# A change to a kernel

A Trainium2 kernel in raw Bass. Each change is traced through the code before it is run; then its result is given, and at the end why.

## The inputs

From the reference program:

~~~python
D_MODEL = 1024
BATCH = 1
SEQ = 256
DEPTH = 2
HEAD_DIM = 64
MEM_DIM = D_MODEL // 4
MEM_HEADS = MEM_DIM // HEAD_DIM
MEM_LEN = 256
FOX_DIM = D_MODEL - MEM_DIM
FOX_HEADS = FOX_DIM // HEAD_DIM
CONV_DIM = D_MODEL - MEM_DIM
CONV_WIDTH = 31
Q_BLOCK = 128
D_FF = ((8 * D_MODEL // 3 + 127) // 128) * 128
N_EXPERTS = 8
TOP_K = 2
EXPERT_FF = 7 * D_MODEL // 2
EXPERT_BLOCK = 128
N_FOX = (DEPTH + 1) // 2
N_CONV = DEPTH // 2
EPS = 1e-6
NEG_INF = -1e30
DEPTH_2 = 1
CHUNK = 64
N_DIFF_HEADS = 4
N_SB_HEADS = 8
DIFF_WIDTH = N_DIFF_HEADS * 2 * HEAD_DIM
SB_WIDTH = N_SB_HEADS * HEAD_DIM
MIX_WIDTH = DIFF_WIDTH + SB_WIDTH
IN_WIDTH = 3 * MIX_WIDTH
D_FF_2 = 4 * D_MODEL
ROPE_THETA = 10000.0
NORM_EPS = 1e-6
N_MOD = 6
_drawn_inputs = setup_inputs
def setup_inputs(seed=0):
    out = dict(first_inputs(seed))
    for name, value in second_inputs(seed + 1).items():
        if name != "x":
            out[name + "_2"] = value
    return out
def setup_inputs(seed=0):
    import zlib
    import numpy as np
    out = dict(_drawn_inputs(seed))
    spreads = {}
    factors = {'norm_mix': 3.631,
     'norm_mem': 8.0,
     'g_mq': 8.0,
     'g_mk': 8.0,
     'fox_g_q': 8.0,
     'fox_g_k': 7.895,
     'conv_b_in': 3.987,
     'conv_dw_b': 3.052,
     'conv_ln_g': 4.541,
     'conv_ln_b': 5.178,
     'ada_b_2': 3.416,
     'mix_norm_g_2': 8.0,
     'lambda_q1_2': 8.0,
     'lambda_k1_2': 8.0,
     'lambda_k2_2': 8.0,
     'diff_subln_g_2': 158.892,
     'ffn_norm_g_2': 18.603,
     'final_norm_g_2': 23.795}
    for name, (base, spread) in spreads.items():
        noise = np.random.default_rng([zlib.crc32(name.encode()), seed]).standard_normal(out[name].shape)
        drawn = base * np.exp(spread * noise) if base else spread * noise
        out[name] = __import__('jax').numpy.asarray(drawn.astype(out[name].dtype))
    for name, factor in factors.items():
        out[name] = (out[name] * factor).astype(out[name].dtype)
    return out
~~~

## The kernel

This version passes the check below. Parts that the changes do not touch are left out, as marked.

~~~python
from contextlib import ExitStack
import numpy as np
import concourse.bass as bass
from concourse import mybir
F32 = mybir.dt.float32
F32R = mybir.dt.float32r
I32 = mybir.dt.int32
U32 = mybir.dt.uint32
ALU = mybir.AluOpType
ACT = mybir.ActivationFunctionType
AX_X = mybir.AxisListType.X
P = 128
D = 1024
KT = D // P
T = 256
TT = T // P
# ... lines 17 to 20 left out
MEM = MEM_HEADS * HD
# ... lines 22 to 44 left out
    return max(n for n, (chunk, _) in enumerate(order) if chunk == c) + 1
# ... lines 46 to 53 left out
MAXBLK = E + EXTRA
# ... lines 55 to 62 left out
C_ID, C_HEAD, C_ONES = 0, P, 2 * P
C_EPS = 3 * P
C_ROT = C_EPS + 1
# ... lines 66 to 117 left out
FF0_CH = FF0 // T
FF2_CH = FF2 // T
# ... lines 120 to 140 left out
UNITS_A = (["mk0", "mv0", "mq0"] + [f"{w}{j}" for j in range(3) for w in ("fq", "fk", "fv")]
           + [f"fo{j}" for j in range(4)] + FF0_ORDER + ["mk1", "mv1", "mq1"] + CI_ORDER
           + [f"co{j}" for j in range(4)])
UNITS_B = ([f"{w}{j}" for j in range(2) for w in ("sq", "sk", "sv")] + [f"{w}{j}" for w in ("dk", "dq", "dv")
           for j in range(2)] + [f"wo{j}" for j in range(4)]
           + ffn_order(FF2_CH, ("a",), "b"))
UNITS = UNITS_A + UNITS_B
NUMBER = {name: n for n, name in enumerate(UNITS)}
SPLIT = [name for name in UNITS if not name.startswith("ada")]
POS = {name: p for p, name in enumerate(SPLIT)}
# ... lines 151 to 158 left out
POS0 = len([name for name in UNITS_A if name in POS])
MOE_ORDER = [(name[0], int(name[1:]), half) for name in ffn_order(MOE_CH, ("g", "u"), "d") for half in range(2)]
MOE_UNITS = len(MOE_ORDER)
ACT_TURN = MOE_ORDER.index(("d", 0, 0))
assert MOE_UNITS % RAW == 0 and MOE_UNITS % SPL == 0
MOE_USES = {6: ["T0", "T2", "T4", "T6", "G1"], 7: ["T1", "T3", "T5", "G0"]}
MOE_BANK = {use: (b, len(uses), j) for b, uses in MOE_USES.items() for j, use in enumerate(uses)}
class Sessions:
    def __init__(self):
        self.fills, self.drains, self.at = [0] * 8, [0] * 8, {}
    def add(self, name, bank, own_signal=False, own_drain=False):
        assert name not in self.at, name
        self.at[name] = (bank, self.fills[bank] + 1, self.drains[bank])
        if not own_drain:
            self.drains[bank] += 1
        if not own_signal:
            self.fills[bank] += 1
def build(nc, x_dram, mem_dram, c_dram, cst_dram, cols_dram, main_dram, moe_dram, out):
    ctx = ExitStack()
    with ctx:
# ... lines 179 to 181 left out
        def sem(name):
            if name not in sems:
                sems[name] = ctx.enter_context(nc.semaphore(name))
            return sems[name]
# ... lines 186 to 192 left out
        hT = sb("hT", [P, KT, T])
        big = sb("big", [P, 8192])
        sqz = sb("sqz", [P, 2048])
# ... lines 196 to 218 left out
        kept = sb("kept", [P, 2, TT])
# ... lines 220 to 235 left out
        def cc(at, n=P):
            return cst[:, at:at + n]
        ident, headones, ones, rot = cc(C_ID), cc(C_HEAD), cc(C_ONES), cc(C_ROT)
# ... lines 239 to 241 left out
        def view(at, a, b, base=None):
# ... lines 243 to 255 left out
        mv1 = view(6400, TT, MEM)
# ... lines 257 to 259 left out
        y_tok = big[:, 2048:3072]
# ... lines 261 to 263 left out
        y_kept = y_got[0]
        sq4 = big[:, 5888:7936]
        sel = view(5120, TT, CAP)
        scat = big[:, 5376:5376 + T]
# ... lines 268 to 293 left out
        ps = ctx.enter_context(nc.psum_tensor("ps", [P, 8, 512], F32))
# ... lines 295 to 299 left out
        S = Sessions()
# ... lines 301 to 317 left out
        def add_maps(kinds):
            first = len(maps)
# ... lines 320 to 386 left out
        S.add("mcum", 5)
# ... lines 388 to 398 stand in the diff
        ROT_AT = {14: 0, 17: 1, 19: 2, 21: 3}
# ... lines 400 to 442 left out
        def bank(name):
            return ps[:, S.at[name][0], :]
        def claim(pe, name):
            b, _, k = S.at[name]
            if k:
                pe.wait_ge(sem(f"drained{b}"), k)
        def wait_filled(eng, name):
            b, k, _ = S.at[name]
            eng.wait_ge(sem(f"filled{b}"), k)
        def wait_drained(eng, name):
            b, _, k = S.at[name]
            eng.wait_ge(sem(f"drained{b}"), k + 1)
        def filled(name):
            return sem(f"filled{S.at[name][0]}")
# ... lines 457 to 462 stand in the diff
            eng.wait_ge(sem("unit_done"), past_moe(POS[name] + 1, nb))
        def wait_loaded(eng, n, nb=None):
            turns = 16 * (n // RAW + 1)
            eng.wait_ge(sem(f"ring_loaded{n % RAW}"), turns if nb is None else nb * (16 * MOE_UNITS // RAW) + turns)
        RAW_STREAM = {name: r for r, name in enumerate(
            ("mem0", "x", "ffn0", "mem1", "mix1", "ffn1", "mix2", "ffn2", "final"))}
        SPLIT_STREAM = {name: s for s, name in enumerate(("mem0", "x", "ffn0", "mem1", "mix1", "mix2", "ffn2"))}
        def wait_raw(eng, name, k=KT - 1):
            eng.wait_ge(sem("norm_raw"), KT * RAW_STREAM[name] + k + 1)
        def wait_hi(eng, name, k=KT - 1):
            eng.wait_ge(sem("norm_hi"), KT * SPLIT_STREAM[name] + k + 1)
        POOL_TILES = {"mem0": 0, "x": 0, "ffn0": 0, "mem1": KT, "mix1": 0, "mix2": 0, "ffn2": 0}
        def wait_lo(eng, name, k=None):
            before = list(POOL_TILES)[:SPLIT_STREAM[name]]
            by_pool, mine = sum(POOL_TILES[b] for b in before), POOL_TILES[name]
            if mine and (k is None or k < mine):
                eng.wait_ge(sem("norm_lo_pool"), by_pool + (mine if k is None else k + 1))
            if mine < KT and (k is None or k >= mine):
                eng.wait_ge(sem("norm_lo_dve"), KT * len(before) - by_pool + (KT if k is None else k + 1) - mine)
        block = ctx.enter_context(nc.Block())
        @block.sync
        def _(sp):
            def load(n, nb=None):
# ... lines 486 to 493 left out
                src = main_dram[n:n + 1, :, :].rearrange("a p f -> p (a f)")
                sp.dma_start(raw[:, n % RAW, :], src).then_inc(sem(f"ring_loaded{n % RAW}"), 16)
            def load_expert(j, e):
                s = (U0 + j) % RAW
                src = moe_dram[e, j:j + 1, :, :].rearrange("a b p f -> p (a b f)")
# ... lines 499 to 517 left out
            for j in range(MOE_UNITS):
                sp.wait_ge(sem("lo_ready"), POS0 + j - RAW + 1)
                load_expert(j, slice(0, 1))
                if j == 20:
                    sp.wait_ge(sem("x_scattered"), 16 * 2 * TT)
                    sp.dma_start(x_blk, x_rows[1:2, :, :].rearrange("a p f -> p (a f)")).then_inc(sem("x_loaded"), 16)
            sp.wait_ge(sem("moe_plan"), 2)
            nb = sp.value_load(nbt[0:1, 0:1], min_val=E, max_val=MAXBLK)
            last = sp.value_load(nbt[0:1, 1:2], min_val=E - 1, max_val=MAXBLK - 1)
            with sp.Fori(0, last) as i:
                e = sp.value_load(etab[0:1, bass.ds(i + 1, 1)], min_val=0, max_val=E - 1)
                for j in range(MOE_UNITS):
                    sp.wait_ge(sem("lo_ready"), i * MOE_UNITS + POS0 + MOE_UNITS + j - RAW + 1)
                    load_expert(j, bass.ds(e, 1))
                    if j == 12:
                        sp.wait_ge(sem("moe_y"), i * 2 + 3)
                        sp.dma_start(y_rows[bass.ds(i, 1), :, :].rearrange("a p f -> p (a f)"),
                                     y_tok).then_inc(sem("y_stored"), 16)
                    if j == 20:
                        b, per, use = MOE_BANK["G1"]
                        sp.wait_ge(sem(f"moe_filled{b}"), i * per + use + 1)
                        sp.dma_start(x_blk, x_rows[bass.ds(i + 2, 1), :, :].rearrange("a p f -> p (a f)")).then_inc(
# ... lines 540 to 551 stand in the diff
                pool.memset(keys[:, :, :], 0.0).then_inc(sem(name), 1)
            def subtract_hi(name, src=normed):
                for k in range(POOL_TILES[name]):
                    wait_hi(pool, name, k)
                    pool.tensor_tensor(xl[:, k, :], src[:, k, :], xh[:, k, :].bitcast(F32),
# ... lines 557 to 610 left out
            pool.memset(y_tok[:, 0:1], 0.0).then_inc(sem("moe_y"), 1)
            pool.memset(marks[:, 0:1], 0.0).then_inc(sem("y_stored"), 1)
# ... lines 613 to 631 left out
            last = pool.value_load(nbt[0:1, 1:2], min_val=E - 1, max_val=MAXBLK - 1)
            pool.wait_ge(sem("x_scattered"), 16 * 2 * TT)
            pool.wait_ge(sem("moe_kept"), 2)
            pool.wait_ge(sem("y_stored"), last * 16 + 1)
# ... lines 636 to 650 left out
                                   ALU.add).then_inc(sem("y_kept"), 1)
# ... lines 652 to 670 left out
        def _(act):
# ... lines 672 to 676 left out
            def split_hi(p, nb=None):
                n = NUMBER[SPLIT[p]]
                wait_loaded(act, n, nb)
                if p >= SPL:
                    wait_done(act, SPLIT[p - SPL], nb)
                act.activation(wh[:, p % SPL, :], raw[:, n % RAW, :], ACT.Copy).then_inc(sem("hi_ready"), 1)
            def split_after(name, nb=None):
                p = POS[name] + SPL
                if p >= len(SPLIT):
                    return
                if nb is None and p >= POS0:
                    wait_loaded(act, U0 + p - POS0)
                    wait_done(act, name)
                    act.activation(wh[:, p % SPL, :], raw[:, (U0 + p - POS0) % RAW, :],
                                   ACT.Copy).then_inc(sem("hi_ready"), 1)
                else:
                    split_hi(p, nb)
            def square(src, dst, j):
                act.activation(dst[:, 512 * j:512 * j + 512], pair_of(src, j), ACT.Square).then_inc(sem("norm_sq"), 1)
# ... lines 696 to 708 left out
            def norm_hi(name, src=normed):
                for k in range(KT):
                    wait_raw(act, name, k)
                    act.activation(xh[:, k, :], src[:, k, :], ACT.Copy).then_inc(sem("norm_hi"), 1)
            def norm_hi_shifted(name, at):
                for k in range(KT):
                    wait_raw(act, name, k)
                    act.activation(xh[:, k, :], normed[:, k, :], ACT.Identity,
                                   bias=mod[:, at + k:at + k + 1]).then_inc(sem("norm_hi"), 1)
# ... lines 718 to 814 left out
            def attention(rng, meanwhile=None, before=None):
                n, a0 = len(rng), rng[0]
                for i in range(n + PV_LAG + 1):
# ... lines 818 to 839 left out
                                       ACT.Copy).then_inc(sem("mix_hi"), 1)
                    if meanwhile:
# ... lines 842 to 855 stand in the diff
                wait_drained(act, name)
                act.activation(ah[:, c % 2, :], sg[:, c % 2, :], ACT.Copy).then_inc(sem("hid_hi"), 1)
            for name in ffn_order(FF0_CH, ("g", "u"), "d"):
# ... lines 859 to 867 left out
                if name == f"u{FF0_CH - 1}":
                    norm_hi("mem1")
            wait_lo(act, "mem1")
            warm(ACT.Sqrt)
            for j in range(4):
# ... lines 873 to 880 stand in the diff
            values_out("mv1", mv1)
# ... lines 882 to 884 left out
            def diagonals(first, last):
                for n in range(first, last):
# ... lines 887 to 962 left out
            act.wait_ge(sem("rms"), BY_TOKEN.index(4) + 1)
# ... lines 964 to 971 left out
                act.activation(four_of(xgh, j), bank(f"gather{j}"), ACT.Copy).then_inc(sem("gather_hi"), 1)
# ... lines 973 to 979 stand in the diff
                    act.wait_ge(sem("unit_done"), past(MOE_UNITS) + POS0 + j + 1)
                    act.activation(wh[:, p % SPL, :], raw[:, n % RAW, :], ACT.Copy).then_inc(sem("hi_ready"), 1)
                def turned_hi(c):
                    b, per, use = MOE_BANK[f"T{c}"]
                    act.wait_ge(sem(f"moe_filled{b}"), past(per) + use + 1)
                    act.activation(ah[:, c % 2, :], ps[:, b, :], ACT.Copy).then_inc(sem("moe_hid_hi"), 1)
                for j in range(first, end):
                    kind, c, half = MOE_ORDER[j]
                    if kind == "g" and half == 1:
                        act.wait_ge(sem("unit_done"), past(MOE_UNITS) + POS0 + j + 1)
# ... lines 990 to 996 stand in the diff
                        b, per, use = MOE_BANK[f"G{half}"]
                        act.wait_ge(sem(f"moe_filled{b}"), past(per) + use + 1)
                        act.activation(four_of(xgh, half), ps[:, b, :], ACT.Copy).then_inc(sem("gather_hi"), 1)
            def block_out(past):
                act.wait_ge(sem("y_stored"), past(16) + 1)
                for g in range(2):
                    act.activation(y_tok[:, 512 * g:512 * g + 512], ps[:, 4 + g, :],
                                   ACT.Copy).then_inc(sem("moe_y"), 1)
            block_units(0, ACT_TURN, lambda per: 0)
            with act.Fori(0, last) as i:
                warm(ACT.Silu)
                block_units(ACT_TURN, MOE_UNITS, lambda per: i * per)
# ... lines 1009 to 1015 stand in the diff
                wait_drained(act, f"scat{j}")
# ... lines 1017 to 1022 stand in the diff
                if kind == "sq":
                    wait_done(act, name, nb)
                    act.activation(pair_of(qT, 2 + j), bank(name), ACT.Copy, scale=SCALE).then_inc(drained(name), 1)
                elif kind == "sk":
                    wait_done(act, name, nb)
                    src = bank(name).rearrange("p (a b) -> p a b", a=2)
                    act.activation(kz[0:HD, 8 + 4 * j:12 + 4 * j:2, :], src[0:HD, :, :], ACT.Copy)
                    act.activation(kz[HD:P, 9 + 4 * j:12 + 4 * j:2, :], src[HD:P, :, :],
# ... lines 1031 to 1095 left out
            sub_sd(3)
            sub_hi(2)
# ... lines 1098 to 1111 stand in the diff
                if name[0] == "a":
                    hidden_hi(c, name)
            warm(ACT.Sqrt)
            for j in range(4):
                wait_drained(act, f"down2_{j}")
                square(hT, sqz, j)
            norm_sd_by_token(7)
        @block.tensor
        def _(pe):
# ... lines 1121 to 1126 left out
            def weights(name, k, nb=None):
                pe.wait_ge(sem("lo_ready"), past_moe(POS[name] + 1, nb))
                s = POS[name] % SPL
                return [w[:, s, :].rearrange("p (k n) -> p k n", k=k) for w in (wh, wl)]
            def turn(name, pieces):
                claim(pe, name)
                for at, src in pieces:
                    ins = pe.transpose(bank(name)[:, at:at + P], src, ident)
                ins.then_inc(filled(name), 1)
            def norm_sum(k, src=sqz):
                claim(pe, f"nsum{k}")
                for j in range(KT):
                    if j % 2 == 0:
# ... lines 1140 to 1157 stand in the diff
                pe.wait_ge(sem("rms"), BY_TOKEN.index(k) + 1)
                claim(pe, f"nrms{k}")
                for t in range(TT):
                    ins = pe.transpose(bank(f"nrms{k}")[:, P * t:P * t + P], rcol[:, t:t + 1].broadcast_to([P, P]), ident)
                ins.then_inc(filled(f"nrms{k}"), 1)
                if idle:
                    keep_running(idle, 12)
            def head_sum(k):
# ... lines 1166 to 1172 left out
                ins.then_inc(filled(f"qsum{k}"), 1)
# ... lines 1174 to 1182 left out
            def by_channels(name, nb=None, ready=None, half_done=None):
# ... lines 1184 to 1194 left out
                ins.then_inc(sem("unit_done"), 1)
            def arriving(stream):
                return lambda k: wait_lo(pe, stream, k)
            def by_tokens(name, nb=None, half_done=None):
                h, l = weights(name, KT, nb)
                claim(pe, name)
                for t in range(TT):
                    for k in range(KT):
                        c = slice(P * t, P * t + P)
                        ins = exact(bank(name)[:, T * t:T * t + T], (xh[:, k, c], xl[:, k, c]), (h[:, k, :], l[:, k, :]),
                                    k == 0, k == KT - 1)
                    if half_done and t == 0:
                        half_done()
                ins.then_inc(sem("unit_done"), 1)
            def by_heads(name, w, n, stream):
                claim(pe, name)
                for k in range(KT):
# ... lines 1212 to 1218 stand in the diff
                h, l = weights(name, 2, nb)
                pe.wait_ge(sem("hid_lo"), count)
                a = [t[:, c % 2, :].rearrange("p (k n) -> p k n", k=2) for t in (ah, al)]
                for o in range(KT):
                    for k in range(2):
                        n = slice(P * o, P * o + P)
# ... lines 1225 to 1230 stand in the diff
                for _ in range(n):
                    pe.transpose(bank(name)[:, 0:P], ident, ident)
            claim(pe, "idle_start")
            pe.wait_ge(sem("idle_tile"), 1)
            for _ in range(20):
                mm(bank("idle_start")[:, 0:P], idle_tile, idle_tile, start=True, stop=True)
            pe.wait_ge(sem("ld_cst"), 16)
            norm_sum(0)
# ... lines 1239 to 1243 left out
            mm(bank("lam")[:, 0:2], ones, lam[:, 0:2], start=True, stop=True).then_inc(filled("lam"), 1)
# ... lines 1245 to 1303 left out
                    ins.then_inc(sem("unit_done"), 1)
# ... lines 1305 to 1339 left out
            def attention(rng, meanwhile=None):
                n, a0 = len(rng), rng[0]
                for i in range(n + PV_LAG):
# ... lines 1343 to 1356 left out
                    if 0 <= i - PV_LAG < n:
# ... lines 1358 to 1365 left out
                        last = m["kind"] != "diff" or a % 2 == 1
                        mm(o[:, 0:T], m["v"][0], pT[:, 0:T], start=not second, stop=False, skip_group_check=True)
                        if m["kind"] == "mem":
                            ins = mm(o[:, 0:T], m["v"][1], pT[:, T:2 * T], start=False, stop=last,
                                     skip_group_check=True)
                        else:
                            ins = mm(o[:, P:T], m["v"][1], pT[:, T:T + P], start=False, stop=last,
                                     skip_group_check=True)
# ... lines 1374 to 1377 left out
            for name in ffn_order(FF0_CH, ("g", "u"), "d"):
                c = int(name[1:])
                if name[0] == "d":
# ... lines 1381 to 1389 stand in the diff
                by_channels(name)
# ... lines 1391 to 1395 left out
            def convolve(first, last):
                for n in range(first, last):
# ... lines 1398 to 1407 left out
            def co_part(name, k0, outs, rows=None):
                h, l = weights(name, 2)
                first, last = name == "co0", name == "co3"
# ... lines 1411 to 1419 left out
            def lnvar(cs):
                for c in cs:
                    pe.wait_ge(sem("ln_sq"), c + 1)
                    ins = mm(bank("lnvar")[:, 0:T], ones, sqz[:, T * c:T * c + T], start=(c == 0), stop=(c == CT - 1),
                             skip_group_check=True)
# ... lines 1425 to 1451 left out
                ins.then_inc(sem("unit_done"), 1)
# ... lines 1453 to 1455 left out
                pe.wait_ge(sem("norm_sq"), 4 * k + j + 1)
# ... lines 1457 to 1460 left out
            def router_pair(j):
# ... lines 1462 to 1465 left out
                for k in (2 * j, 2 * j + 1):
                    ins = mm(bank("router")[0:E, 0:T], router_w[:, k, :], hT[:, k, :], start=(k == 0), stop=(k == KT - 1),
                             skip_group_check=True)
# ... lines 1469 to 1493 left out
            mm(b[:, 2 * E:3 * E], ones, M[:, E:2 * E], start=False, stop=True,
               skip_group_check=True).then_inc(filled("mcum"), 1)
            def gather(psum, j):
                for c in range(4):
                    for t in range(TT):
                        ins = mm(psum[:, CAP * c:CAP * c + CAP], z_tok[:, t, P * (4 * j + c):P * (4 * j + c) + P],
# ... lines 1500 to 1504 left out
            for j in range(2):
                claim(pe, f"gather{j}")
# ... lines 1507 to 1525 stand in the diff
                def unit(j, k):
                    p = POS0 + j
                    pe.wait_ge(sem("lo_ready"), i * MOE_UNITS + p + 1)
                    return [w[:, p % SPL, :].rearrange("p (k n) -> p k n", k=k) for w in (wh, wl)]
                def spare(use):
                    b, per, at = MOE_BANK[use]
                    pe.wait_ge(sem(f"moe_drained{b}"), i * per + at + 1)
                    return ps[:, b, :], sem(f"moe_filled{b}")
                def spare_drained(use):
                    b, per, at = MOE_BANK[use]
                    pe.wait_ge(sem(f"moe_drained{b}"), i * per + at + 2)
                def turned(c):
                    pe.wait_ge(sem("moe_prod"), i * MOE_CH + c + 1)
                    psum, done = spare(f"T{c}")
# ... lines 1540 to 1542 left out
                def next_rows(g):
                    psum, done = spare(f"G{g}")
# ... lines 1545 to 1548 left out
                for j, (kind, c, half) in enumerate(MOE_ORDER):
# ... lines 1550 to 1564 left out
                                pe.wait_ge(sem("moe_y"), i * 2 + 1)
# ... lines 1566 to 1574 left out
                    ins.then_inc(sem("unit_done"), 1)
                    if (kind, half) == ("g", 1) and c >= 1:
                        turned(c - 1)
                    if (kind, c) == ("d", MOE_CH - 2):
                        if half == 0:
                            turned(MOE_CH - 1)
                            pe.wait_ge(sem("x_loaded"), i * 16 + 16)
                        next_rows(half)
            for b in (6, 7):
                pe.wait_ge(sem(f"moe_drained{b}"), nb * len(MOE_USES[b]) + 1)
            pe.wait_ge(sem("last_sel"), 1)
# ... lines 1586 to 1598 stand in the diff
                    wait_drained(pe, name)
                for i in pair(g):
                    s, k, q = bank(f"sbs{i}"), kz[:, 8 + i, :], qT[:, 4 + i // 2, :]
                    claim(pe, f"sbs{i}")
                    mm(s[:, 0:T], k[:, 0:P], q, start=True, stop=True)
                    mm(s[:, T:T + P], k[:, P:T], q[:, P:T], start=True, stop=True).then_inc(filled(f"sbs{i}"), 1)
            def sb_suffix(g):
                for i in pair(g):
# ... lines 1607 to 1611 left out
                    mm(x[:, T:T + P], sufx, m[:, T:T + P], start=True, stop=True,
                       skip_group_check=True).then_inc(filled(f"sbx{i}"), 1)
            def sb_out(g):
                wait_drained(pe, f"sv{g // 2}")
                claim(pe, f"sbo{g}")
                for i in pair(g):
# ... lines 1618 to 1621 left out
                    mm(o[:, P:T], v[1], sb_a[:, i % 2, T:T + P], start=False, stop=True,
                       skip_group_check=True).then_inc(sem("sb_pv"), 1)
# ... lines 1624 to 1693 left out
            wo_part("wo2", SB_ROWS, (1,), first=True)
            sub_spread(3)
            for name in ("wo0", "wo1", "wo2"):
                wo_part(name, DIFF_ROWS).then_inc(sem("unit_done"), 1)
            wo_part("wo3", (*SB_ROWS, *DIFF_ROWS), first=True).then_inc(sem("unit_done"), 1)
            norm_sum_by_token(6, "idle_ffn2")
# ... lines 1700 to 1706 stand in the diff
        @block.vector
        def _(dve):
# ... lines 1709 to 1720 left out
            def split_lo(p, nb=None):
                n = NUMBER[SPLIT[p]]
                dve.wait_ge(sem("hi_ready"), past_moe(p + 1, nb))
                rest(wl[:, p % SPL, :], raw[:, n % RAW, :], wh[:, p % SPL, :]).then_inc(sem("lo_ready"), 1)
            def split_after(name, nb=None):
                p = POS[name] + SPL
                if p >= len(SPLIT):
                    return
                if nb is None and p >= POS0:
                    dve.wait_ge(sem("hi_ready"), p + 1)
                    rest(wl[:, p % SPL, :], raw[:, (U0 + p - POS0) % RAW, :],
                         wh[:, p % SPL, :]).then_inc(sem("lo_ready"), 1)
                else:
                    split_lo(p, nb)
# ... lines 1735 to 1886 left out
            def attention(rng, meanwhile=None, beside=None):
                n, a0 = len(rng), rng[0]
                for i in range(n + PV_LAG + 1):
# ... lines 1890 to 1918 left out
                    if 0 <= i - PV_LAG - 1 < n and (i - PV_LAG - 1) % 2 == 1:
# ... lines 1920 to 1924 left out
                        else:
                            dve.wait_ge(sem("mix_hi"), g + 1)
# ... lines 1927 to 1941 stand in the diff
            def modulation(j):
# ... lines 1943 to 1951 left out
            for name in ffn_order(FF0_CH, ("g", "u"), "d"):
# ... lines 1953 to 1958 left out
                n = NUMBER[SPLIT[POS[name] + SPL]] + 1
                while UNITS[n] not in POS:
                    modulation(int(UNITS[n][3:]))
                    n += 1
                if name == "g1":
                    dve.wait_ge(sem("ld_mem1"), 16)
                    wait_lo(dve, "ffn0")
                    norm_raw(mem1, gains(V_MEM + 8), rn_mem[:, :])
# ... lines 1967 to 1972 stand in the diff
            link(V.tensor_tensor(mod[:, :], mod[:, :], cols[:, V_ADA:V_ADA + 48], ALU.add))
# ... lines 1974 to 2117 left out
            V.tensor_scalar(klast[:, :, :], kcol[:, :, :], pexp[:, 9:10], None, ALU.subtract).then_inc(sem("moe_last"), 1)
            for j in range(2):
# ... lines 2120 to 2126 stand in the diff
            V.tensor_copy(yidx[:, :, :], kfl[:, :, :]).then_inc(sem("moe_kept"), 1)
            dve.wait_ge(sem("moe_plan"), 2)
            nb = dve.value_load(nbt[0:1, 0:1], min_val=E, max_val=MAXBLK)
            with dve.Fori(0, nb) as i:
                def split_next(j):
                    n, p = U0 + j + SPL, POS0 + j + SPL
                    dve.wait_ge(sem("hi_ready"), i * MOE_UNITS + p + 1)
                    rest(wl[:, p % SPL, :], raw[:, n % RAW, :], wh[:, p % SPL, :]).then_inc(sem("lo_ready"), 1)
                def turned_lo(c):
# ... lines 2136 to 2141 stand in the diff
                        dve.wait_ge(sem("moe_silu"), i * MOE_CH + c + 1)
                        V.tensor_tensor(sg[:, c % 2, :], sg[:, c % 2, :], ps[:, 2 * (c % 2) + 1, :],
# ... lines 2144 to 2150 stand in the diff
                        b = MOE_BANK[f"G{half}"][0]
                        dve.wait_ge(sem("gather_hi"), i * 2 + 2 + half + 1)
                        rest(four_of(xgl, half), ps[:, b, :], four_of(xgh, half)).then_inc(sem(f"moe_drained{b}"), 1)
# ... lines 2154 to 2164 stand in the diff
            def rope(r):
                j = r % 2
# ... lines 2167 to 2274 left out
            def gated_residual(name, j, at):
                for t in range(2):
                    o = 2 * j + t
# ... lines 2278 to 2288 stand in the diff
            for name in ffn_order(FF2_CH, ("a",), "b"):
                c = int(name[1:])
                if name[0] == "a":
                    wait_done(dve, name, nb)
                    if c >= 2:
                        dve.wait_ge(sem("hid_lo"), FF0_CH + c - 1)
# ... lines 2295 to 2303 stand in the diff
def units_by_columns(w):
    return w.reshape(KT, P, -1, T).transpose(2, 1, 0, 3).reshape(-1, P, UW)
def units_by_rows(w):
    return w.reshape(-1, 2, P, D).transpose(0, 2, 1, 3).reshape(-1, P, UW)
def main_units(A):
    fox, kv, win = A["fox_w_in"][0], A["w_mem_kv"], A["w_in_2"][0]
    by_name = {}
    def put(prefixes, units):
        per = len(units) // len(prefixes)
# ... lines 2313 to 2336 left out
    for j, (kind, c, half) in enumerate(MOE_ORDER):
# ... lines 2338 to 2350 left out
    for at, name in ((V_MIX, "norm_mix"), (V_MEM, "norm_mem"), (V_FFN, "norm_ffn"), (V_CB, "conv_b_in"),
                     (V_DWB, "conv_dw_b"), (V_LNG, "conv_ln_g"), (V_LNB, "conv_ln_b"), (V_MIX2, "mix_norm_g_2"),
                     (V_FFN2, "ffn_norm_g_2"), (V_FIN2, "final_norm_g_2"), (V_SUB, "diff_subln_g_2"),
                     (V_ADA, "ada_b_2"), (V_TAP, "conv_dw")):
        put(at, A[name])
    for at, name in ((V_FGQ, "fox_g_q"), (V_FGK, "fox_g_k"), (V_GMQ, "g_mq"), (V_GMK, "g_mk")):
# ... lines 2357 to 2382 left out
~~~

## The check

Each version is built for the chip and then run in the instruction-level simulator with its race detector on. The run must end, and the outputs must be finite and agree with the reference within bounds. A version can fail by a data race, a semaphore race, a deadlock, NaN or inf, wrong values, a read of memory that it has not written, or a refusal by the build. The simulator fills memory that was never written with NaN and refuses most reads of bytes that still belong to an earlier tile.

## Change 1, to the kernel above

~~~diff
--- before.py
+++ after.py
@@ -388,11 +388,13 @@
         for j in range(2):
             S.add(f"gather{j}", MOE_BANK[f"G{j}"][0], own_drain=True)
         before_moe = list(S.drains)
+        S.add("scatT", 1)
         for j in range(4):
-            S.add(f"scat{j}", (6, 7, 4, 5)[j])
-        S.add("scatT", 1)
-        S.add("nsum5", 0)
-        S.add("nrms5", 0, own_drain=True)
+            S.add(f"kept{j}", (2, 3, 6, 7)[j])
+        for j in range(4):
+            S.add(f"scat{j}", (0, 4, 5, 1)[j])
+        S.add("nsum5", 2)
+        S.add("nrms5", 2, own_drain=True)
         S.add("idle_mix2", 7, own_signal=True, own_drain=True)
         ROPED = ("dk0", "dk1", "dq0", "dq1")
         WIN = UNITS_B[:12]
@@ -457,6 +459,14 @@
         def drained(name):
             return sem(f"drained{S.at[name][0]}")
         BY_TOKEN = (2, 4, 5, 6, 7)
+        SQ_ADDS = [(2, 1), (2, 2), (3, 1), (3, 2), (3, 3), (6, 1), (6, 2), (7, 1)]
+        SUM_PAIRS = {2: (0, 3), 5: (0, 1, 2, 3), 6: (0, 3), 7: (0, 2, 3)}
+        def squares_in(eng, k, j):
+            added = [n for n, (norm, _) in enumerate(SQ_ADDS) if norm == k]
+            if j == 0 and added:
+                eng.wait_ge(sem("sq_added"), added[-1] + 1)
+            else:
+                eng.wait_ge(sem("norm_sq"), 4 * k + j + 1)
         def past_moe(count, nb):
             return count if nb is None else nb * MOE_UNITS + count
         def wait_done(eng, name, nb=None):
@@ -540,12 +550,10 @@
                             sem("x_loaded"), 16)
             for n in range(U0, len(UNITS)):
                 load(n, nb)
-            for half in range(2):
-                k = KT // 2 * half
-                wait_raw(sp, "final", k + KT // 2 - 1)
-                sp.dma_start(out[:, T * k:T * (k + KT // 2)],
-                             sqz[:, T * k:T * (k + KT // 2)]).then_inc(sem("stored"), 16)
-            sp.wait_ge(sem("stored"), 32)
+            for k in range(0, KT, 2):
+                wait_raw(sp, "final", k + 1)
+                sp.dma_start(out[:, T * k:T * (k + 2)], sqz[:, T * k:T * (k + 2)]).then_inc(sem("stored"), 16)
+            sp.wait_ge(sem("stored"), 16 * KT // 2)
         @block.gpsimd
         def _(pool):
             def zero_keys(keys, name):
@@ -842,14 +850,16 @@
                         meanwhile(i)
             split_after("fo0")
             warm(ACT.Sqrt)
-            for j in range(4):
+            split_after("fo1")
+            for j in range(3):
                 wait_drained(act, f"fo{j}")
                 square(hT, sqz, j)
-                if 0 < j < 3:
-                    split_after(f"fo{j}")
+            split_after("fo2")
+            wait_drained(act, "fo3")
+            square(hT, sqz, 3)
             norm_sd_by_token(2)
+            norm_hi("ffn0")
             split_after("fo3")
-            norm_hi("ffn0")
             act.wait_ge(sem("ld_c"), 16)
             act.activation(c_row, c_row, ACT.Silu).then_inc(sem("c_ready"), 1)
             def hidden_hi(c, name):
@@ -873,8 +883,8 @@
                 wait_drained(act, f"down0_{j}")
                 square(hT, sqz, j)
             qk_square(8)
+            split_after("mk1")
             norm_sd(3, rn)
-            split_after("mk1")
             wait_done(act, "mv1")
             norm_hi("mix1")
             split_after("mv1")
@@ -973,7 +983,7 @@
             act.wait_ge(sem("moe_plan"), 2)
             nb = act.value_load(nbt[0:1, 0:1], min_val=E, max_val=MAXBLK)
             last = act.value_load(nbt[0:1, 1:2], min_val=E - 1, max_val=MAXBLK - 1)
-            def block_units(first, end, past):
+            def block_units(first, end, past, beyond=True):
                 def split_next(j):
                     n, p = U0 + j + SPL, POS0 + j + SPL
                     act.wait_ge(sem(f"ring_loaded{n % RAW}"), past(16 * MOE_UNITS // RAW) + 16 * (n // RAW + 1))
@@ -990,7 +1000,8 @@
                         act.activation(sg[:, c % 2, :], ps[:, 2 * (c % 2), :], ACT.Silu).then_inc(sem("moe_silu"), 1)
                     if (kind, c, half) == ("d", MOE_CH - 2, 0):
                         turned_hi(MOE_CH - 1)
-                    split_next(j)
+                    if beyond or j < MOE_UNITS - 1:
+                        split_next(j)
                     if kind == "g" and half == 1 and c >= 1:
                         turned_hi(c - 1)
                     if (kind, c) == ("d", MOE_CH - 2):
@@ -1009,7 +1020,8 @@
                 block_units(0, 3, lambda per: i * per + per)
                 block_out(lambda per: i * per)
                 block_units(3, ACT_TURN, lambda per: i * per + per)
-            block_units(ACT_TURN, MOE_UNITS, lambda per: last * per)
+            block_units(ACT_TURN, MOE_UNITS, lambda per: last * per, beyond=False)
+            act.wait_ge(sem("unit_done"), last * MOE_UNITS + POS0 + MOE_UNITS)
             block_out(lambda per: last * per)
             warm(ACT.Sqrt)
             for j in range(4):
@@ -1017,6 +1029,7 @@
                 square(hT, sqz, j)
             norm_sd_by_token(5)
             norm_hi_shifted("mix2", 0)
+            split_hi(POS[UNITS_B[2]], nb)
             act.wait_ge(sem("keys_zeroed"), 2)
             def taken(name):
                 kind, j = name[:2], int(name[2])
@@ -1098,14 +1111,19 @@
             sub_hi(3)
             wait_done(act, "wo0", nb)
             split_after("wo0", nb)
-            for j in range(4):
+            wait_drained(act, "wo0")
+            square(hT, sqz, 0)
+            wait_done(act, "wo1", nb)
+            split_after("wo1", nb)
+            for j in (1, 2):
                 wait_drained(act, f"wo{j}")
                 square(hT, sqz, j)
-                if 0 < j < 3:
-                    split_after(f"wo{j}", nb)
+            split_after("wo2", nb)
+            wait_drained(act, "wo3")
+            square(hT, sqz, 3)
             norm_sd_by_token(6)
+            norm_hi_shifted("ffn2", 24)
             split_after("wo3", nb)
-            norm_hi_shifted("ffn2", 24)
             for name in ffn_order(FF2_CH, ("a",), "b"):
                 c = int(name[1:])
                 split_after(name, nb)
@@ -1140,18 +1158,19 @@
                         pe.wait_ge(sem("norm_sq"), 4 * k + j // 2 + 1)
                     ins = mm(bank(f"nsum{k}")[:, 0:T], ones, src[:, T * j:T * j + T], start=(j == 0), stop=(j == KT - 1))
                 ins.then_inc(filled(f"nsum{k}"), 1)
-            def add_by_token(k, c, src):
+            def add_by_token(k, c, src, first=0, last=KT - 1):
                 for t in range(TT):
                     at = T * c + P * t
-                    ins = mm(bank(f"nsum{k}")[:, t:t + 1], src[:, at:at + P], ones[:, 0:1], start=(c == 0 and t == 0),
-                             stop=(c == KT - 1), skip_group_check=True)
+                    ins = mm(bank(f"nsum{k}")[:, t:t + 1], src[:, at:at + P], ones[:, 0:1], start=(c == first and t == 0),
+                             stop=(c == last), skip_group_check=True)
                 return ins
             def norm_sum_by_token(k, idle):
                 claim(pe, f"nsum{k}")
-                for c in range(KT):
-                    if c % 2 == 0:
-                        pe.wait_ge(sem("norm_sq"), 4 * k + c // 2 + 1)
-                    ins = add_by_token(k, c, sqz)
+                pairs = SUM_PAIRS[k]
+                for j in pairs:
+                    squares_in(pe, k, j)
+                    for c in (2 * j, 2 * j + 1):
+                        ins = add_by_token(k, c, sqz, 2 * pairs[0], 2 * pairs[-1] + 1)
                 ins.then_inc(filled(f"nsum{k}"), 1)
                 if idle:
                     keep_running(idle, 2)
@@ -1212,7 +1231,7 @@
                     wait_raw(pe, stream, k)
                     ins = mm(bank(name)[0:n, 0:T], w[:, k, :], normed[:, k, :], start=(k == 0), stop=(k == KT - 1))
                 ins.then_inc(filled(name), 1)
-            def down(name, acc, c, last, count, nb=None):
+            def down(name, acc, c, last, count, nb=None, pair_done=None):
                 if c == 0:
                     for j in range(4):
                         claim(pe, f"{acc}{j}")
@@ -1225,6 +1244,8 @@
                         ins = exact(bank(f"{acc}{o // 2}")[:, T * (o % 2):T * (o % 2) + T], (h[:, k, n], l[:, k, n]),
                                     (a[0][:, k, :], a[1][:, k, :]), c == 0 and k == 0 and o % 2 == 0,
                                     c == last and k == 1, skip_group_check=True)
+                    if pair_done and o in (1, 3, 5):
+                        ins.then_inc(sem(pair_done), 1)
                 ins.then_inc(sem("unit_done"), 1)
             def keep_running(name, n):
                 claim(pe, name)
@@ -1381,9 +1402,14 @@
                     down(name, "down0_", c, FF0_CH - 1, c + 1)
                 else:
                     by_channels(name, ready=arriving("ffn0") if name == "g0" else None)
+            def norm_sum_of_added(k):
+                claim(pe, f"nsum{k}")
+                squares_in(pe, k, 0)
+                for c in range(2):
+                    ins = mm(bank(f"nsum{k}")[:, 0:T], ones, sqz[:, T * c:T * c + T], start=(c == 0), stop=(c == 1))
+                ins.then_inc(filled(f"nsum{k}"), 1)
             by_channels("mk1", ready=arriving("mem1"))
-            norm_sum(3)
-            by_tokens("mv1")
+            by_tokens("mv1", half_done=lambda: norm_sum_of_added(3))
             head_sum(8)
             by_channels("mq1", ready=arriving("mix1"))
             for name in CI_ORDER:
@@ -1507,19 +1533,16 @@
                 gather(bank(f"gather{j}"), j).then_inc(filled(f"gather{j}"), 1)
             pe.wait_ge(sem("moe_plan"), 2)
             nb = pe.value_load(nbt[0:1, 0:1], min_val=E, max_val=MAXBLK)
-            def tokens_of_earlier_blocks(psum, j):
+            def tokens_of_earlier_blocks(j):
+                turn(f"kept{j}", [(T * c + P * t, y_kept[:, t, P * (2 * j + c):P * (2 * j + c) + P])
+                                  for c in range(2) for t in range(TT)])
+            def scatter(j):
+                claim(pe, f"scat{j}")
                 for c in range(2):
                     o = 2 * j + c
-                    for t in range(TT):
-                        at = T * c + P * t
-                        mm(psum[:, at:at + P], y_kept[:, t, P * o:P * o + P], ident, start=(c == 0 and t == 0), stop=False,
-                           skip_group_check=True)
-            def scatter(psum, j):
-                for c in range(2):
-                    o = 2 * j + c
-                    ins = mm(psum[:, T * c:T * c + T], y_tok[:, P * o:P * o + P], scat, start=False, stop=True,
+                    ins = mm(bank(f"scat{j}")[:, T * c:T * c + T], y_tok[:, P * o:P * o + P], scat, start=True, stop=True,
                              skip_group_check=True)
-                return ins
+                ins.then_inc(filled(f"scat{j}"), 1)
             for b in (0, 1, 2, 3, 6, 7):
                 pe.wait_ge(sem(f"drained{b}"), before_moe[b])
             with pe.Fori(0, nb) as i:
@@ -1586,13 +1609,11 @@
             turn("scatT", [(P * t, last_sel[:, t, :]) for t in range(TT)])
             pe.wait_ge(sem("y_kept"), TT)
             for j in range(4):
-                if j == 2:
-                    pe.wait_ge(sem("moe_y"), nb * 2 + 1)
-                claim(pe, f"scat{j}")
-                tokens_of_earlier_blocks(bank(f"scat{j}"), j)
+                tokens_of_earlier_blocks(j)
             wait_drained(pe, "scatT")
+            pe.wait_ge(sem("moe_y"), nb * 2 + 1)
             for j in range(4):
-                scatter(bank(f"scat{j}"), j).then_inc(filled(f"scat{j}"), 1)
+                scatter(j)
             norm_sum_by_token(5, "idle_mix2")
             def sb_scores(g):
                 for name in (f"sq{g // 2}", f"sk{g // 2}"):
@@ -1700,7 +1721,7 @@
             for name in ffn_order(FF2_CH, ("a",), "b"):
                 c = int(name[1:])
                 if name[0] == "b":
-                    down(name, "down2_", c, FF2_CH - 1, FF0_CH + c + 1, nb)
+                    down(name, "down2_", c, FF2_CH - 1, FF0_CH + c + 1, nb, "last_pair" if c == FF2_CH - 1 else None)
                 else:
                     by_channels(name, nb, arriving("ffn2") if name == "a0" else None)
             norm_sum_by_token(7, None)
@@ -1927,15 +1948,25 @@
                             rest(xl[:, to, :], o, xh[:, to, :]).then_inc(drained(f"pv{g}"), 1)
                     if meanwhile:
                         meanwhile(i)
+            def add_squares(k, j):
+                n = SQ_ADDS.index((k, j))
+                dve.wait_ge(sem("norm_sq"), 4 * k + j + 1)
+                if j > 1:
+                    dve.wait_ge(sem("sq_added"), n)
+                V.tensor_tensor(sqz[:, 0:512], sqz[:, 0:512], sqz[:, 512 * j:512 * j + 512],
+                                ALU.add).then_inc(sem("sq_added"), 1)
             def residual(name, j):
                 h2 = pair_of(hT, j)
                 V.tensor_tensor(h2, h2, bank(name), ALU.add).then_inc(drained(name), 1)
             split_after("fo0")
-            for j in range(4):
+            for j in range(3):
                 wait_done(dve, f"fo{j}")
                 residual(f"fo{j}", j)
-                if j == 1:
-                    split_after("fo1")
+            split_after("fo1")
+            add_squares(2, 1)
+            add_squares(2, 2)
+            wait_done(dve, "fo3")
+            residual("fo3", 3)
             split_after("fo2")
             norm_split("ffn0", hT, gains(V_FFN), norm_rms_by_token(2))
             split_after("fo3")
@@ -1967,6 +1998,8 @@
             for j in range(4):
                 wait_done(dve, f"d{FF0_CH - 1}")
                 residual(f"down0_{j}", j)
+            for j in (1, 2, 3):
+                add_squares(3, j)
             norm_rms(3, rn)
             norm_split("mix1", hT, gains(V_MIX + 8), rn[:, :])
             dve.wait_ge(sem("ada_done"), ADA_UNITS)
@@ -2120,7 +2153,6 @@
                 dve.wait_ge(sem("gather_hi"), j + 1)
                 rest(four_of(xgl, j), bank(f"gather{j}"),
                      four_of(xgh, j)).then_inc(sem(f"moe_drained{MOE_BANK[f'G{j}'][0]}"), 1)
-            split_after("co3")
             link(V.tensor_scalar(kept[:, :, :], kcol[:, :, :], pexp[:, 9:10], None, ALU.is_lt))
             V.tensor_tensor(gkept[:, :, :], gcol[:, :, :], kept[:, :, :], ALU.mult).then_inc(sem("moe_kept"), 1)
             link(V.tensor_tensor(kfl[:, :, :], kcol[:, :, :], kept[:, :, :], ALU.mult))
@@ -2136,6 +2168,7 @@
                     b = MOE_BANK[f"T{c}"][0]
                     dve.wait_ge(sem("moe_hid_hi"), i * MOE_CH + c + 1)
                     rest(al[:, c % 2, :], ps[:, b, :], ah[:, c % 2, :]).then_inc(sem(f"moe_drained{b}"), 1)
+                split_next(-1)
                 for j, (kind, c, half) in enumerate(MOE_ORDER):
                     if (kind, half) == ("u", 1):
                         dve.wait_ge(sem("unit_done"), i * MOE_UNITS + POS0 + j + 1)
@@ -2144,7 +2177,8 @@
                                         ALU.mult).then_inc(sem("moe_prod"), 1)
                     if (kind, c, half) == ("d", MOE_CH - 2, 0):
                         turned_lo(MOE_CH - 1)
-                    split_next(j)
+                    if j < MOE_UNITS - 1:
+                        split_next(j)
                     if (kind, half) == ("g", 1) and c >= 1:
                         turned_lo(c - 1)
                     if (kind, c) == ("d", MOE_CH - 2):
@@ -2154,11 +2188,16 @@
             wait_filled(dve, "scatT")
             V.tensor_copy(scat, bank("scatT")[:, 0:T]).then_inc(drained("scatT"), 1)
             for j in range(4):
+                wait_filled(dve, f"kept{j}")
+                residual(f"kept{j}", j)
+            for j in range(4):
                 wait_filled(dve, f"scat{j}")
+                wait_drained(dve, f"kept{j}")
                 residual(f"scat{j}", j)
             root = norm_rms_by_token(5)
             dve.wait_ge(sem("gs_ready"), 1)
             norm_shifted("mix2", gs[:, 0, :], root, 0)
+            split_lo(POS[UNITS_B[2]], nb)
             cos2 = cc(C_COS, T).unsqueeze(1).broadcast_to([P, 2, T])
             sin2 = cc(C_SIN, T).unsqueeze(1).broadcast_to([P, 2, T])
             dve.wait_ge(sem("keys_zeroed"), 2)
@@ -2278,11 +2317,16 @@
                     ins = stt(hT[:, o, :], bank(name)[:, T * t:T * t + T], mod[:, at + o:at + o + 1], hT[:, o, :],
                               ALU.mult, ALU.add)
                 ins.then_inc(drained(name), 1)
-            for j in range(4):
+            for j in range(3):
                 wait_done(dve, f"wo{j}", nb)
                 gated_residual(f"wo{j}", j, 16)
-                if j < 2:
-                    split_after(f"wo{j}", nb)
+                if j == 0:
+                    split_after("wo0", nb)
+            split_after("wo1", nb)
+            add_squares(6, 1)
+            add_squares(6, 2)
+            wait_done(dve, "wo3", nb)
+            gated_residual("wo3", 3, 16)
             split_after("wo2", nb)
             norm_shifted("ffn2", gs[:, 1, :], norm_rms_by_token(6), 24)
             split_after("wo3", nb)
@@ -2295,9 +2339,12 @@
                     link(V.tensor_scalar(sg[:, c % 2, :], bank(name), 0.0, None, ALU.max))
                     V.tensor_tensor(sg[:, c % 2, :], sg[:, c % 2, :], bank(name), ALU.mult).then_inc(drained(name), 1)
                 split_after(name, nb)
-            for j in range(4):
-                wait_done(dve, f"b{FF2_CH - 1}", nb)
+            for j in range(3):
+                dve.wait_ge(sem("last_pair"), j + 1)
                 gated_residual(f"down2_{j}", j, 40)
+            add_squares(7, 1)
+            wait_done(dve, f"b{FF2_CH - 1}", nb)
+            gated_residual("down2_3", 3, 40)
             norm_raw(hT, gains(V_FIN2), norm_rms_by_token(7))
 def rope_count(j):
     return 2 * min(j, 2) + max(0, j - 2)
~~~

### Trace

1. Hunks in order.
 - Sessions: scatT first on bank 1; new kept0-3 on banks 2,3,6,7; scat0-3 on 0,4,5,1; nsum5/nrms5 on bank 2.
 - SQ_ADDS, SUM_PAIRS, squares_in; new semaphore sq_added.
 - SP: four output DMAs from sqz.
 - ACT: norm 2 reordered; split_after("mk1") ahead of norm_sd(3); the last block drops one split (`beyond`); an explicit unit_done wait; split_hi of UNITS_B[2]; norm 6 reordered.
 - PE: add_by_token gets first/last; sums over SUM_PAIRS; down gets `last_pair`; norm_sum_of_added(3) runs inside mv1; kept transposes; scatter becomes separate groups.
 - DVE: add_squares; split_after("co3") becomes split_next(-1); kept residuals; split_lo of UNITS_B[2]; last_pair waits.

2. Does sq_added match its waits? The indices are (2,1)=0, (2,2)=1, (3,1..3)=2..4, (6,1)=5, (6,2)=6, (7,1)=7. DVE issues them in that order, one increment each. PE waits 2, 5, 7 and 8 for norms 2, 3, 6 and 7. Each j>1 add waits for n earlier increments, so the same-engine read-after-write on sqz[:,0:512] is ordered. The Trainium skill says DVE program order alone does not give that; the wait does. An add with j=1 waits norm_sq 4k+2, so squares 0 and 1 have both landed.

3. Are all pairs summed once? Norms 2 and 6: pair 0 holds 0+1+2, plus pair 3. Norm 7: pair 0 holds 0+1, plus 2 and 3. Norm 3: pair 0 holds all four, and `for c in range(2)` covers it. Norm 5 sums four raw pairs. First and last are 0 and 7 in each by-token call, so the start and stop flags are as before. In squares_in, j==0 with adds waits sq_added; j=3 waits norm_sq 4k+4. Closed.

4. Can ACT overwrite sqz while DVE still adds? The next norm's squares follow an ACT root taken from nsum, which PE filled only after the final sq_added. For norm 7, "final" writes sqz after the root, which follows all PE reads. Closed.

5. Norm 2 deadlock? ACT: split fo1 (needs fo1 done), squares 0,1,2, split fo2, square 3. DVE: residuals 0,1,2, split_lo for fo1, adds (norm_sq 10, 11), residual 3, split for fo2. Square 2 needs drained fo2, already issued by DVE. norm_hi("ffn0") needs only norm_raw, and DVE's fo3 split follows norm_split. No cycle. Norm 6: ACT splits wo0 before square 0, and DVE's wo0 split follows residual 0; wo1 is split by ACT before square 1, and DVE reaches its side after residual 2. No cycle.

6. Norm 3: PE reaches mv1 and after t=0 runs norm_sum_of_added(3), waiting for sq_added 5. DVE's adds need norm_sq 14..16, which ACT makes after the down0 drains, before qk_square(8). ACT then needs mk1 done for split_after, and PE has done mk1 before mv1. norm_sd(3) waits the nsum fill, which mv1's second half does not hold up. The question of whether nsum3 shares mv1's bank or drain order rests on session lines left out.

7. The MoE split counts. DVE formerly made p=POS0-1+SPL before the loop. split_next(-1) gives n=U0-1+SPL, p=POS0-1+SPL and wait hi_ready i*MOE_UNITS+p+1. For i=0 this equals the removed call, whose raw slot was (U0+p-POS0)%RAW, the same slot. For i=1 it equals the former j=MOE_UNITS-1 split of i=0, since MOE_UNITS is a multiple of RAW and SPL. The ACT side still makes that split in every block but the last. The one missing at the end is position POS0+SPL-1 past the loop.

8. Does UNITS_B[2] match it? POS[UNITS_B[2]]=POS0+2, so SPL must be 3. SPL's line is left out. MOE_CH is 7 by T0..T6, MOE_UNITS is 42, and 42%3 is 0, so 3 is admissible. split_hi then waits for SPLIT[p-3], which is co3 with nb: unit_done nb*42+POS0, all blocks done. It precedes the later taken/split calls on ACT, and split_lo precedes them on DVE, so hi_ready and lo_ready stay in order. sq0 and sk0 were split at j=39 and 40 of the last block. Closed given 3.

9. Can the delayed lo_ready starve SP? load_expert j waits POS0+j-RAW+1, so the co3-side split gates only j=RAW+2 onward; moe_plan is not made from those loads in any printed line. After the loop, the UNITS_B[2] split needs its own slot's load, which is gated by positions RAW earlier. Closed on the printed lines.

10. Last block_out: the dropped split carried the unit_done wait. The new wait last*42+POS0+42 is the completion of all last-block units, so ACT reads banks 4,5 after PE stopped. Closed.

11. PSUM reuse after the loop. kept0/1 on banks 2,3 and scat0 on 0: ACT's silu and DVE's product read banks 0-3, and the product increments moe_prod, for which PE's final turned(6) waited. Banks 6,7: PE waits moe_drained nb*len+1. Banks 4,5 (scat1, scat2): PE waits moe_y nb*2+1 before any scatter. Bank 1 (scat3): claim waits the scatT drain. nsum5 on 2 waits the kept0 drain. idle_mix2 on 7 waits kept3. No collision found.

12. kept arithmetic: the old product y_kept.T @ ident equals the new transpose, at the same columns T*c+P*t. y_kept was already a matmul operand paired with ident; the transpose writes the fp32 bank. Scatter uses start=True for c=0 and c=1 in one bank. The Trainium skill's PSUM page says a second start clears bits, not data; nothing accumulates afterwards, so the first half survives. DVE adds kept, waits drained kept, then adds scat to hT. ACT squares wait drained scat. Closed.

13. nrms5 on bank 2 with own_drain: a later session on bank 2 counts no drain for it. If DVE reads that root from PSUM tile by tile while PE begins a unit after the first mix2 tile, a unit placed on bank 2 could race. Banks of WIN are left out, so this stays open.

14. last_pair: increments after o=1,3,5 in the final b unit only; o=1 completes down2_0, and so on. DVE waits 1,2,3 and reads a bank PE has left. o=7 carries only unit_done. add_squares(7,1) needs norm_sq 30 from ACT, which waits only the first two drains; PE's last down needs hid_lo from Pool, which needs nothing more from DVE, since DVE has left the loop. Closed.

15. Output: k=0,2,4,6, wait_raw k+1, final count 16*8//2=64, four DMAs of 16. Slices cover 0..2048. Closed.

16. Weighing: no printed line shows a fault. The riskiest new accesses are the scatter into banks 4,5, closed by `pe.wait_ge(sem("moe_y"), nb * 2 + 1)`, and the in-place sqz adds, closed by sq_added. What is left is the unseen bank assignment for WIN and nsum3, and SPL. The forecast is a pass, with a bank 2 race as the main alternative.

Verdict before the run: it passes the check (chance of passing: 77 in 100).

### Result

The version passed the check. It also gave the right result on a Trainium2 chip.

## Why change 1 passed

A near version failed with a data race:

~~~text
PsumBankConflict: PSUM bank conflict (core 0): Activation READ(ps) and the earlier PE WRITE(ps) both use PSUM bank 4, partitions 0-31, and nothing orders them: the earlier instruction is PE instruction #7765 and engine Activation is only synchronized with PE instructions through #7756.
Prior Instruction I-7955 :  PE Matmult out=[dt.float32@ps_set+2048:[[4096, 128], [1, 512]]] in=[dt.float32r@wh_set+3072:[[6144, 128], [1, 512]], dt.float32r@al_set+384:[[1024, 128], [1, 128]]] start_tensor_calc=False stop_tensor_calc=True tile_size=(128, 128) tile_position=(0, 0) 
[cut]
~~~

From that version to this one (the hunks that bear on the fault; 5 others are left out):

~~~diff
--- before.py
+++ after.py
@@ -1020,4 +1022,5 @@
                 block_units(3, ACT_TURN, lambda per: i * per + per)
             block_units(ACT_TURN, MOE_UNITS, lambda per: last * per, beyond=False)
+            act.wait_ge(sem("unit_done"), last * MOE_UNITS + POS0 + MOE_UNITS)
             block_out(lambda per: last * per)
             warm(ACT.Sqrt)
~~~

The weakest place is the end of the last expert block. `block_units(..., beyond=False)` drops the split at j = MOE_UNITS - 1. In the kernel before the change, that split's `act.wait_ge(sem("unit_done"), past(MOE_UNITS) + POS0 + j + 1)` held ACT until PE had finished the last unit. `block_out` itself waits only on `y_stored` before it reads `ps[:, 4 + g, :]`.

The version that passes adds `act.wait_ge(sem("unit_done"), last * MOE_UNITS + POS0 + MOE_UNITS)`, which is the same value as the dropped wait.

The near version has `beyond=False` without that line. Its message fits: the ACT read of `ps` in bank 4 is ordered with PE only through #7756, while #7765 still writes there. The printed write is at `ps_set+2048`, the start of bank 4, with `stop_tensor_calc=True`. The reader is not printed as an instruction, so `block_out` is the likely one.

The rule that decides the case comes from the message: two engines on one bank and the same partitions need an ordering. The Trainium skill's PSUM page agrees, asking for a guard by bank and quadrant. The other differences between the two versions, 5 hunks that are not printed, were not run apart from this line.

The trace in hindsight. The forecast was right. Step 10 decided it: it names the wait lost with the dropped split and recomputes its replacement, last*42+POS0+42. 

Step 8 used SPL = 3 as a condition, since the line is left out; the message's `wh_set` row of 6144, three slots of 2048, confirms it. Step 6 left the banks of nsum3 and mv1 open, and step 13 left the later users of bank 2 open. The pass of the race detector settles both for the simulator, and the chip run gave the right result. Step 4 did not look at where `qk_square(8)` writes, which is left out, and step 9 leaned on printed lines only.

To carry over. When a change skips the last trip of a prefetch or split helper, list the waits inside the skipped call and check whether a later PSUM read on that engine relied on one of them.
